# A change to a kernel

A Trainium2 kernel in Tile. Each change is traced through the code before it is run; then its result is given, and at the end why.

## The inputs

From the reference program:

~~~python
D_MODEL = 1024
BATCH = 1
SEQ = 256
DEPTH = 1
D_MIX = D_MODEL
D_CONV = D_MIX // 2
CONV_GROUPS = 8
D_GLA = D_MIX - D_CONV
GLA_HEADS = 4
HEAD_V = D_GLA // GLA_HEADS
HEAD_K = HEAD_V // 2
D_GLA_K = GLA_HEADS * HEAD_K
GATE_RANK = 16
GATE_NORMALIZER = 16.0
CHUNK = 64
D_FF = 2816
CONV_WIDTH = 3
EPS = 1e-6
SPLIT_SIZES = (D_CONV, D_CONV, D_CONV,
               D_GLA_K, D_GLA_K, D_GLA, D_GLA,
               GATE_RANK, GATE_RANK)
D_IN = sum(SPLIT_SIZES)
DEPTH_2 = 2
HEAD_DIM = 64
N_HEADS_TOTAL = D_MODEL // HEAD_DIM
N_HEADS_FOX = N_HEADS_TOTAL // 2
N_HEADS_SB = N_HEADS_TOTAL - N_HEADS_FOX
N_HEADS_SWA = N_HEADS_TOTAL
N_KV_SWA = max(1, N_HEADS_SWA // 8)
WINDOW = 128
Q_BLOCK = 128
ROPE_THETA = 500000.0
ROPE_DIM = HEAD_DIM // 4
D_FF_2 = ((8 * D_MODEL // 3 + 127) // 128) * 128
N_EXPERTS = 8
TOP_K = 2
D_FF_EXPERT = 7 * D_MODEL // 2
D_PLE = 256
LN_EPS = 1e-5
N_EVEN = (DEPTH_2 + 1) // 2
N_ODD = DEPTH_2 // 2
DEEPNORM_ALPHA = (2.0 * DEPTH_2) ** 0.25
def setup_inputs(seed=0):
    out = dict(first_inputs(seed))
    for name, value in second_inputs(seed + 1).items():
        if name != "x":
            out[name + "_2"] = value
    return out
def setup_inputs(seed=0):
    import zlib
    import numpy as np
    out = dict(_drawn_inputs(seed))
    spreads = {}
    factors = {'gate_bias_fwd': 3.655, 'gate_bias_bwd': 3.135, 'c_sinks_2': 7.821, 'router_b_2': 6.476}
    for name, (base, spread) in spreads.items():
        noise = np.random.default_rng([zlib.crc32(name.encode()), seed]).standard_normal(out[name].shape)
        drawn = base * np.exp(spread * noise) if base else spread * noise
        out[name] = jnp.asarray(drawn.astype(out[name].dtype))
    for name, factor in factors.items():
        out[name] = (out[name] * factor).astype(out[name].dtype)
    return out
~~~

## The kernel

This version passes the check below. Parts that the changes do not touch are left out, as marked.

~~~python
from contextlib import ExitStack
import numpy as np
import concourse.bass as bass
import concourse.tile as tile
from concourse import mybir
from concourse._compat import with_exitstack
F32 = mybir.dt.float32
F32R = mybir.dt.float32r
I32 = mybir.dt.int32
AF = mybir.ActivationFunctionType
ALU = mybir.AluOpType
AX = mybir.AxisListType
PSUM = bass.MemoryType.PSUM
P = 128
T = 256
D = 1024
NB = D // P
NFF = 2816 // P
NE = 8
# ... lines 20 to 22 left out
ALPHA = 4.0 ** 0.25
NEG = -1.0e30
GW = 2048
class Cols:
    def __init__(self):
        self.n = 0
        self.at = {}
    def add(self, name, n):
        self.at[name] = (self.n, self.n + n)
        self.n += n
# ... lines 33 to 57 left out
    def put(name, v):
        a, b = CONST.at[name]
        c[:, a:b] = v
# ... lines 61 to 106 left out
def _pack(w, cols, kg=4):
# ... lines 108 to 123 left out
def _pack_inputs(x):
    a = {k: np.asarray(v) for k, v in x.items()}
    s = np.zeros((P, SMALL.n), np.float32)
    def put(name, v):
        lo, hi = SMALL.at[name]
        s[:, lo:hi] = v
# ... lines 130 to 150 left out
    moe_gu = a["moe_w_gate_up_2"][0].reshape(NE, 2, 4, P, 2, 7, 512)
    moe_gu = cu(moe_gu.transpose(0, 5, 1, 4, 3, 2, 6)).reshape(NE * 28, P, GW)
# ... lines 153 to 155 left out
    pp = np.concatenate([_pack(a["ple_w_proj_2"][i], _units(0, 1024, 1024)) for i in range(2)])
    return {
        "xt": cu(a["x"][0].T.reshape(NB, P, T).transpose(1, 0, 2)),
        "x": cu(a["x"][0].reshape(2, P, D)),
        "rep": cu(np.stack([a["norm_mix_post"][0], a["norm_ffn_post"][0], a["ln_mix_g_2"][0], a["ln_mix_b_2"][0],
                            a["ln_ffn_g_2"][0], a["ln_ffn_b_2"][0], a["ln_mix_g_2"][1], a["ln_mix_b_2"][1],
                            a["ln_ffn_g_2"][1], a["ln_ffn_b_2"][1]])),
        "pt": cu(a["p_2"][:, 0].transpose(0, 2, 1).reshape(2, 2, P, T).transpose(0, 2, 1, 3)),
# ... lines 164 to 174 left out
        "c_qkv": _pack(a["c_w_qkv_2"][0], [[(1024, 1280)], [(0, 512)], [(512, 1024)]]),
        "c_out": _pack(a["c_w_out_2"][0], _units(0, 1024)),
        "ple_g": pe, "ple_p": pp,
        "moe_gu": moe_gu, "moe_dn": moe_dn,
    }
DUMP = None
@with_exitstack
# ... lines 182 to 188 stand in the diff
    st = ctx.enter_context(tc.tile_pool(name="st", bufs=2))
    gbctx = tc.tile_pool(name="gb", bufs=1, side="right")
    gbp = gbctx.__enter__()
    tctx = tc.tile_pool(name="tmp", bufs=3, side="right")
    tmp = tctx.__enter__()
    mmp = ctx.enter_context(tc.tile_pool(name="mmp", bufs=4, space=PSUM))
    atp = ctx.enter_context(tc.tile_pool(name="atp", bufs=4, space=PSUM))
    def dump(name, ap):
        if DUMP is not None and name in DUMP:
            nc.gpsimd.dma_start(DUMP[name], ap)
    def bank(name="at"):
        return atp.tile([P, 512], F32, name=name, tag="at")
    X = fix.tile([P, 2, D], F32, name="X")
    gb = gbp.tile([P, 2, D], F32, name="gb")
    ictx = tc.tile_pool(name="inp", bufs=1)
    inp = ictx.__enter__()
    yctx = tc.tile_pool(name="yp", bufs=1, side="right")
    yp = yctx.__enter__()
    xt = yp.tile([P, NB, T], F32, name="xt", tag="y2_h")
    cut = SMALL.at["w_fa"][0]
    small1 = tmp.tile([P, cut], F32, name="small1", bufs=1)
    small2 = fix.tile([P, SMALL.n - cut], F32, name="small2")
    cparts = {}
    def load_const(part, pool):
        a, b = CONST_PARTS[part]
        t = pool.tile([P, b - a], F32, name="cst_" + part)
        nc.scalar.dma_start(t, A["const"][:, a:b])
# ... lines 216 to 220 left out
    def load_gb(i, n, gb=gb):
        nc.sync.dma_start(gb[:, 0:n], A["rep"][i:i + n].unsqueeze(0).to_broadcast([P, n, D]))
# ... lines 223 to 225 left out
    def C(name):
        a, b = CONST.at[name]
        for part, (lo, hi) in CONST_PARTS.items():
            if lo <= a < hi:
                return cparts[part][:, a - lo:b - lo]
    def SM(name, k=None):
        a, b = SMALL.at[name]
        src, o = (small1, 0) if b <= cut else (small2, cut)
        return src[:, a - o:b - o] if k is None else src[:, a - o + k:a - o + k + 1]
    def load_masks(pool, names):
        a, b = MASK.at[names[0]][0], MASK.at[names[-1]][1]
        t = pool.tile([P, b - a], I32, name="msk")
        nc.scalar.dma_start(t, A["mask"][:, a:b])
        return {n: t[:, MASK.at[n][0] - a:MASK.at[n][1] - a] for n in names}
    ident, ones = C("ident"), C("ones")
    queue = [("w_in", g) for g in range(12)] + [("w_out", g) for g in (0, 2, 1, 3)]
    queue += [("w_up", g) for g in range(22)] + [("w_down", g) for g in range(12)]
    queue += [("ab_in", g) for g in range(12)] + [("ab_out", g) for g in (0, 2, 1, 3)]
    queue += [("ffn_gu", g) for g in range(22)] + [("ffn_dn", g) for g in range(12)]
    queue += [("ple_p", 0)] + [("ple_g", g) for g in range(4)]
    queue += [("c_qkv", g) for g in range(5)] + [("c_out", g) for g in (0, 2, 1, 3)]
    moe_queue = []
    for half in range(2):
        blocks = [(e, j) for e in range(4 * half, 4 * half + 4) for j in range(7)]
        for up, down in zip(blocks + [None], [None] + blocks):
            if up is not None:
# ... lines 252 to 270 stand in the diff
            self.stop = len(self.halves)
            self.fine = set()
            self.aside = set()
        def pool_of(self, i):
            if self.turn is None or i < self.turn[0]:
                return 0
            return 1 if (i - self.turn[1]) % (self.pools[0][1] + self.pools[1][1]) < self.pools[1][1] else 0
        def load(self):
            while len(self.raws) < self.cap:
                i = len(self.raws)
# ... lines 281 to 294 stand in the diff
                i, h = self.halves[n]
                self.load()
                hi = hlp.tile([P, GW // 2], F32R, name="wh")
                lo = hlp.tile([P, GW // 2], F32R, name="wl")
                step = GW // 8 if i in self.fine else GW // 2
                for c in range(0, GW // 2, step):
                    raw = self.raws[i][:, h * GW // 2 + c:h * GW // 2 + c + step]
                    S.activation(hi[:, c:c + step], raw, AF.Copy)
                    (nc.gpsimd if n in self.aside else V).tensor_tensor(
                        lo[:, c:c + step], raw, hi[:, c:c + step], op=ALU.subtract)
                self.parts.append((hi, lo))
                if n + 1 == len(self.halves) or self.halves[n + 1][0] != i:
# ... lines 307 to 312 stand in the diff
    class Granule:
        def __init__(self, stream, n):
            self.s, self.n = stream, n
        def get(self, h):
            self.s.split(self.n + h + 1 + AHEAD)
            return self.s.parts[self.n + h]
        def free(self, h):
            assert self.s.done == self.n + h
            self.s.done += 1
    main = Stream(queue, RAW)
    for n, key in enumerate(queue[1:], 1):
        if queue[n - 1][0] != key[0] and queue[n - 1][0] in ("w_out", "w_down", "ab_out", "ffn_dn", "c_out"):
            main.aside |= {main.first[n] + 1, main.first[n] + 3}
        if queue[n - 1][0] == "c_out" and key[0] != "c_out":
            main.aside |= {main.first[n] + i for i in range(4)}
    main.fine |= {0, 1, len(queue) - 6, len(queue) - 5}
    stream = [main]
    def granule(key):
        return stream[0].take(key)
    def mm3(o, lh, ll, rh, rl, start, stop):
        TE.matmul(o, lh, rl, start=start, stop=False)
        TE.matmul(o, lh, rh, start=False, stop=False)
        TE.matmul(o, ll, rh, start=False, stop=stop)
    class Split:
        def __init__(self, pool, n, name, tag=None):
            if isinstance(tag, tuple):
                self.h, self.l = (pool.tile([P, n, T], F32R, name=name, tag=t) for t in tag)
                return
            if tag is not None:
                both = pool.tile([P, n, 2, T], F32R, name=name, tag=tag)
                self.h, self.l = both[:, :, 0], both[:, :, 1]
                return
            self.h = pool.tile([P, n, T], F32R, name=name + "_h")
            self.l = pool.tile([P, n, T], F32R, name=name + "_l")
        def put(self, k, src, n=1, parts=slice(0, P)):
            dst_h, dst_l = self.h[parts, k:k + n], self.l[parts, k:k + n]
            S.activation(dst_h, src, AF.Copy)
            V.tensor_tensor(dst_l, src, dst_h, op=ALU.subtract)
    put_off = []
# ... lines 352 to 360 left out
    def proj(key, kb, a, evac, n=512):
        nm = n // P
        banks = [mmp.tile([P, 2, T], F32, name="mm") for _ in range((nm + 1) // 2)]
# ... lines 364 to 369 left out
        for half in range(0, nk, per):
# ... lines 371 to 386 left out
        for tt in range(2):
# ... lines 388 to 401 left out
    def proj_tok(key, kb, a, evac, u=0, pair=None):
        banks = [mmp.tile([P, 512], F32, name="mm") for _ in range(2)]
# ... lines 404 to 411 left out
    def proj_cross(key, a, evac):
        banks = [None, None]
        for u in range(2):
            banks[u] = [mmp.tile([P, 512], F32, name="mm") for _ in range(2)]
            yield from _tok([(granule(key), banks[u], 0, 4, u)], a, NB, evac)
        yield from _tok([(granule(key), banks[u], 4, 4, u) for u in range(2)], a, NB, evac)
    def run(*gens):
        for g in gens:
            for _ in g:
                pass
# ... lines 422 to 434 left out
    def rsqrt(v, n, which, name, scale=1.0, while_=None):
# ... lines 436 to 438 left out
        S.activation(y, v, AF.Sqrt, scale=4.0 * scale, bias=eps[:, which:which + 1])
# ... lines 440 to 448 left out
        V.scalar_tensor_tensor(y, t, 3.0, y, op0=ALU.add, op1=ALU.mult)
# ... lines 450 to 454 left out
        ps = bank()
# ... lines 456 to 460 left out
    class Sums:
# ... lines 462 to 464 left out
        def add(self, col, src, w):
            for tt in range(2):
                self.n += 1
                TE.matmul(self.ps[:, 2 * col + tt:2 * col + tt + 1], src[:, tt * P:tt * P + P], w,
                          start=(self.n == 1), stop=(self.n == 2 * self.total))
# ... lines 470 to 472 left out
    def sq_of(src, n=1):
# ... lines 474 to 478 left out
    def turn_in(tt, then, halves=(0, 1)):
        for h in halves:
            def turn(h=h):
# ... lines 482 to 492 left out
    def split_in(a, tt, halves=(0, 1)):
        turn_in(tt, split_half(a, tt), halves)
    class PreNorm:
# ... lines 496 to 500 left out
        def put(self, k, src, ts_=slice(0, T)):
            g = SM(self.g, k)
            S.activation(self.a.h[:, k, ts_], src, AF.Copy, scale=g)
            V.scalar_tensor_tensor(self.a.l[:, k, ts_], src, g, self.a.h[:, k, ts_], op0=ALU.mult, op1=ALU.subtract)
# ... lines 505 to 515 left out
        def sums(self):
# ... lines 517 to 527 left out
    def post_rms(row, pool, tag, then):
# ... lines 529 to 532 left out
        def evac(u, tt, ps):
            cs = slice(u * 512, u * 512 + 512)
# ... lines 535 to 537 left out
            if u == 1:
# ... lines 539 to 541 left out
                for q in range(2):
                    cs = slice(q * 512, q * 512 + 512)
# ... lines 544 to 548 left out
        S.activation(dst, src, AF.Copy, scale=w1)
# ... lines 550 to 559 left out
    with tc.tile_pool(name="gla", bufs=1, side="right") as gp, tc.tile_pool(name="gla2", bufs=2, side="right") as gp2:
# ... lines 561 to 574 left out
        V.tensor_tensor(wlr_l, wlr, wlr_h, op=ALU.subtract)
# ... lines 576 to 610 left out
        V.tensor_tensor(R2, R, R, op=ALU.mult)
# ... lines 612 to 614 left out
        for tt in range(2):
            pre = bank()
            TE.matmul(pre, lra[:, tt * P:tt * P + P], gaug, start=True, stop=True)
            t = gp2.tile([P, 512], F32, name="gt", tag="scm")
# ... lines 619 to 694 left out
        def head_out(h, sm_):
# ... lines 696 to 700 left out
            for d in range(2):
                for c in range(4):
# ... lines 703 to 705 left out
                    cs = slice(c * 64, c * 64 + 64)
# ... lines 707 to 724 left out
    with tc.tile_pool(name="mo", bufs=1, side="right") as mo:
# ... lines 726 to 746 left out
    with tc.tile_pool(name="cgv", bufs=2, side="right") as cgp:
        def conv_evac(j):
            got = {}
# ... lines 750 to 761 left out
        first = [mmp.tile([P, 512], F32, name="mm") for _ in range(2)]
# ... lines 763 to 779 left out
        for tt in range(2):
# ... lines 781 to 790 left out
    with tc.tile_pool(name="mo", bufs=1, side="right") as mo:
# ... lines 792 to 797 left out
    class LayerNorm:
        def __init__(self, row, then, gb=gb):
            if row is not None:
                load_gb(row, 2)
            sqrt_soon()
            self.then, self.gb = then, gb
            self.st = st.tile([P, 2, 2, 6], F32, name="ln_st")
        def evac(self, u, tt, ps):
            xs = X[:, tt, u * 512:u * 512 + 512]
            V.scalar_tensor_tensor(xs, xs, ALPHA, ps, op0=ALU.mult, op1=ALU.add)
            self.sums(u, tt)
        def sums(self, u, tt):
            V.bn_stats(self.st[:, tt, u], X[:, tt, u * 512:u * 512 + 512])
            if u == 1:
                self.scale(tt, self.mean(tt))
                self.then(tt)
        def mean(self, tt):
            mv = st.tile([P, 2], F32, name="ln_mv")
            V.bn_aggr(mv, self.st[:, tt])
            return rsqrt(mv[:, 1:2], 1, 1, "ln", while_=lambda: self.centre(tt, mv))
        def centre(self, tt, mv):
            for u in range(2):
                cs = slice(u * 512, u * 512 + 512)
                V.scalar_tensor_tensor(X[:, tt, cs], X[:, tt, cs], mv[:, 0:1], self.gb[:, 0, cs],
                                       op0=ALU.subtract, op1=ALU.mult)
        def scale(self, tt, r):
            for u in range(2):
                cs = slice(u * 512, u * 512 + 512)
                V.scalar_tensor_tensor(X[:, tt, cs], X[:, tt, cs], r, self.gb[:, 1, cs], op0=ALU.mult, op1=ALU.add)
    class Ple:
        def __init__(self, pool, p, pp):
            self.pool, self.p, self.pp = pool, p, pp
        def side(self):
            g = granule("ple_p")
            banks = [[mmp.tile([P, 512], F32, name="mm") for _ in range(2)] for _ in range(2)]
            for k in range(2):
                hi, lo = g.get(k)
                for u in range(2):
                    w = slice(u * 512, u * 512 + 512)
                    for tt in range(2):
                        ts_ = slice(tt * P, tt * P + P)
                        mm3(banks[u][tt], self.p.h[:, k, ts_], self.p.l[:, k, ts_], hi[:, w], lo[:, w],
                            start=(k == 0), stop=(k == 1))
                        if k == 1:
                            S.activation(self.pp[:, tt, w], banks[u][tt], AF.Copy)
                    if u == 1:
                        g.free(k)
                    flush_once()
                    yield
        def gate(self, a, then):
            def evac(u, tt, ps):
                cs = slice(u * 512, u * 512 + 512)
                t = self.pool.tile([P, 512], F32, name="sg", tag="sg", bufs=2)
                S.activation(t, ps, AF.Sigmoid)
                V.tensor_tensor(t, t, self.pp[:, tt, cs], op=ALU.mult)
                V.tensor_tensor(X[:, tt, cs], X[:, tt, cs], t, op=ALU.add)
                then(u, tt)
            for u in range(2):
                yield from proj_tok("ple_g", NB, a, evac, u, pair=0)
# ... lines 857 to 870 left out
    with tc.tile_pool(name="att", bufs=1, side="right") as ap_, tc.tile_pool(name="att2", bufs=3, side="right") as aw:
# ... lines 872 to 894 left out
        V.tensor_tensor(wfa_l, wfa, wfa_h, op=ALU.subtract)
# ... lines 896 to 903 left out
        S.activation(ft, ft, AF.Exp, scale=-1.0)
        S.activation(ft, ft, AF.Ln, bias=1.0)
        V.tensor_scalar(lfT, pf[:8, :T], b_f, 0.0, op0=ALU.add, op1=ALU.min)
        V.tensor_tensor(lfT, lfT, ft, op=ALU.subtract)
# ... lines 908 to 910 left out
        pt = bank()
        for tt in range(2):
# ... lines 913 to 950 left out
        def turned(h, e):
            pt = bank()
# ... lines 953 to 1017 left out
        ln = LayerNorm(2, lambda tt: split_in(a, tt))
# ... lines 1019 to 1032 left out
    with tc.tile_pool(name="cgv", bufs=2, side="right") as cgp:
        u0 = hid.tile([P, 2, T], F32, name="u0")
        def evac_first(u, tt, ps):
            S.activation(u0[:, tt], ps[:, 0:T], AF.Silu)
            V.tensor_tensor(u0[:, tt], u0[:, tt], ps[:, T:], op=ALU.mult)
            if tt == 1:
                def back():
                    pb = atp.tile([P, 2, T], F32, name="ub", tag="at")
# ... lines 1041 to 1044 left out
                put_off.append(back)
        run(proj_tok("ffn_gu", NB, a, evac_first, pair=0))
        for j in range(1, 11):
# ... lines 1048 to 1054 left out
            run(proj("ffn_gu", NB, a, evac))
    with tc.tile_pool(name="ple", bufs=1) as pl:
        pt = pl.tile([P, 2, T], F32, name="pt")
        nc.scalar.dma_start(pt, A["pt"][0])
        pts = Split(pl, 2, "pts")
        pts.put(0, pt, 2)
        ple = Ple(pl, pts, pl.tile([P, 2, D], F32, name="pp"))
        a = Split(inp, NB, "a")
        ln = LayerNorm(4, lambda tt: split_in(a, tt))
# ... lines 1064 to 1069 stand in the diff
        dump("x4", X)
        a2 = Split(hid2, NB, "a2")
        run(ple.gate(a, lambda u, tt: split_in(a2, tt, (u,))))
        flush()
    a = a2
    dump("x5", X)
# ... lines 1076 to 1087 stand in the diff
    onesb = fix.tile([P, P], BF, name="onesb")
    V.tensor_copy(strib, C("stri"))
    V.tensor_copy(onesb, ones)
    with tc.tile_pool(name="swa", bufs=1, side="right") as ap_, tc.tile_pool(name="swa2", bufs=3, side="right") as aw:
        load_const("swa", ap_)
        qT = ap_.tile([P, NB, T], F32, name="qT", tag="qT")
        kT = ap_.tile([P, 2, T], F32, name="kT")
        vT = ap_.tile([P, T], F32, name="vT")
        vt = ap_.tile([P, 2, P], F32, name="vt")
        def rope(dst, n):
            pr = bank()
            TE.matmul(pr[:, :n * T], C("rot"), dst, start=True, stop=True)
            t = aw.tile([P, n, T], F32, name="rt", bufs=1)
            V.tensor_tensor(t, pr[:, :n * T].rearrange("p (n t) -> p n t", n=n),
                            C("sin").unsqueeze(1).to_broadcast([P, n, T]), op=ALU.mult)
            V.tensor_tensor(dst, dst, C("cos").unsqueeze(1).to_broadcast([P, n, T]), op=ALU.mult)
            V.tensor_tensor(dst, dst, t, op=ALU.add)
        def evac_kv(j, ps):
            S.activation(kT[:, 0], ps[:, 0], AF.Copy)
            S.activation(vT, ps[:, 1], AF.Copy)
            def more():
                rope(kT[:, 0:1], 1)
                pv = bank()
                for tt in range(2):
                    TE.transpose(pv[:, tt * P:tt * P + P], vT[:, tt * P:tt * P + P], ident)
                S.activation(vt, pv[:, :T].rearrange("p (a b) -> p a b", a=2), AF.Copy)
                def swap():
                    pk = bank()
# ... lines 1116 to 1138 left out
        def swa_values(h, w):
# ... lines 1140 to 1145 left out
            if r == 1:
                src = po[kv * 64:kv * 64 + 64]
                for i in range(2):
                    o_.put(blk, src[:, i:i + 1], 1, slice(i * 64, i * 64 + 64))
        o_ = Split(hid2, NB, "a2")
        xT = []
        wrg = fix.tile([P, 64], F32, name="wrg")
        wrb = fix.tile([P, 64], F32, name="wrb")
        rg = fix.tile([P, 8], F32, name="rg")
        rb = fix.tile([P, 8], F32, name="rb")
        def router():
            w8 = SM("w_router").rearrange("p (k e) -> p k e", e=8)
            for o, v in ((wrg, "ln_r_g"), (wrb, "ln_r_b")):
                V.tensor_tensor(o.rearrange("p (k e) -> p k e", e=8), w8,
                                SM(v).unsqueeze(2).to_broadcast([P, 8, 8]), op=ALU.mult)
            def sums():
                ps = bank()
                TE.matmul(ps[:, 0:64], ones, wrg, start=True, stop=False)
                TE.matmul(ps[:, 64:128], ones, wrb, start=False, stop=True)
                V.tensor_reduce(rg, ps[:, 0:64].rearrange("p (k e) -> p e k", e=8), axis=AX.X, op=ALU.add)
                V.tensor_reduce(rb, ps[:, 64:128].rearrange("p (k e) -> p e k", e=8), axis=AX.X, op=ALU.add)
                V.tensor_scalar(rg, rg, -1.0, None, op0=ALU.mult)
                V.tensor_tensor(rb, rb, SM("b_router"), op=ALU.add)
            put_off.append(sums)
        router()
        class RoutedNorm(LayerNorm):
            def sums(self, u, tt):
                V.bn_stats(self.st[:, tt, u], X[:, tt, u * 512:u * 512 + 512])
                if not xT:
                    xT.append(ap_.tile([P, NB, T], F32, name="xT", tag="qT"))
                def then(h, ps):
# ... lines 1177 to 1216 stand in the diff
        def fill():
            count[0] += 1
            if count[0] <= 10:
                F.step(1)
                if count[0] == 10:
                    flush()
            elif count[0] > 26 and count[0] <= 34:
                F2.step(1)
        pipelined(16, swa_scores, turned, swa_values, fill)
# ... lines 1226 to 1259 stand in the diff
                V.tensor_scalar(oh, place, n, None, op0=ALU.is_equal)
                V.tensor_tensor(t8, oh, lg, op=ALU.mult)
                V.tensor_reduce(m, t8, axis=AX.X, op=ALU.add)
            V.tensor_tensor(m2, m2, m1, op=ALU.subtract)
            S.activation(m2, m2, AF.Exp)
            V.tensor_scalar(ga, m2, 1.0, None, op0=ALU.add)
            V.reciprocal(ga, ga)
            V.tensor_tensor(m2, m2, ga, op=ALU.mult)
# ... lines 1268 to 1292 stand in the diff
                self.rk, self.e, self.xg = rk, e, xg
                self.cs = slice((e % 2) * P, (e % 2) * P + P)
                self.hts, self.py = [], []
                self.gT = mw.tile([P, T], F32R, name="gT")
                self.gs = mw.tile([P, 1], F32, name="gslot")
            def gates(self):
                e, rk = self.e, self.rk
                gt_ = mw.tile([P, 2, P], F32, name="gtok", bufs=1)
                for tt in range(2):
                    V.tensor_scalar(gt_[:, tt], iota, rk[:, tt, e:e + 1], sel8[:, tt, e:e + 1],
                                    op0=ALU.is_equal, op1=ALU.mult)
                def turn():
                    pt = bank()
                    for tt in range(2):
                        TE.matmul(pt[:, T:T + 1], gt_[:, tt], comb[:, tt, e:e + 1], start=(tt == 0), stop=(tt == 1))
                    pt2 = bank()
                    for tt in range(2):
                        TE.transpose(pt2[:, tt * P:tt * P + P], gt_[:, tt], ident)
                    S.activation(self.gs, pt[:, T:T + 1], AF.Copy)
                    S.activation(self.gT, pt2[:, :T], AF.Copy)
                put_off.append(turn)
            def up(self, j, before=iter(()), soon=False):
                pg = mmp.tile([P, 512], F32, name="mm")
                pu = mmp.tile([P, 512], F32, name="mm")
                for kh in range(2):
                    if kh == 1:
                        run(before)
                    for ps in (pg, pu):
                        g = granule("moe_gu")
                        for half in range(2):
                            hi, lo = g.get(half)
                            for k in range(2):
                                kk, w = 4 * kh + 2 * half + k, slice(k * 512, k * 512 + 512)
                                mm3(ps, self.xg[:, kk, 0, self.cs], self.xg[:, kk, 1, self.cs], hi[:, w], lo[:, w],
                                    start=(kk == 0), stop=(kk == 7))
# ... lines 1328 to 1334 stand in the diff
                    V.tensor_tensor(sg, sg, pu, op=ALU.mult)
                    put_off.append(turn)
                def turn():
                    pt = bank()
                    for q in range(4):
                        TE.transpose(pt[:, q * P:q * P + P], sg[:, q * P:q * P + P], ident)
                    if soon:
                        split(pt)
                    else:
                        put_off.append(lambda: split(pt))
                def split(pt):
                    hh = mh.tile([P, 4, P], F32R, name="hh")
                    hl = mh.tile([P, 4, P], F32R, name="hl_")
                    pv = pt.rearrange("p (a b) -> p a b", a=4)
                    S.activation(hh, pv, AF.Copy)
                    V.tensor_tensor(hl, pv, hh, op=ALU.subtract)
                    self.hts.append((hh, hl))
                if soon:
                    act()
                else:
                    put_off.append(act)
            def down(self, j, after=iter(())):
                if not self.py:
                    self.py = [bank(), bank()]
                for q in range(2):
                    g = granule("moe_dn")
                    for half in range(2):
                        hi, lo = g.get(half)
                        kk = 2 * q + half
                        hh, hl = self.hts[j]
                        for n in range(2):
                            w = slice(n * 512, n * 512 + 512)
                            mm3(self.py[n], hh[:, kk], hl[:, kk], hi[:, w], lo[:, w],
                                start=(j == 0 and kk == 0), stop=(j == 6 and kk == 3))
# ... lines 1369 to 1375 stand in the diff
                    yh = mh.tile([P, 4, P], F32R, name="hh").rearrange("p a b -> p (a b)")
                    yl = mh.tile([P, 4, P], F32R, name="hl_").rearrange("p a b -> p (a b)")
                    S.activation(yh, self.py[n], AF.Copy, scale=self.gs)
                    V.scalar_tensor_tensor(yl, self.py[n], self.gs, yh, op0=ALU.mult, op1=ALU.subtract)
                    ys.append((yh, yl))
                def scatter():
                    for tt in range(2):
                        for u in range(2):
                            ps = bank()
# ... lines 1385 to 1398 stand in the diff
                ex = Expert(rk, e, xg)
                ex.up(0, coming)
                if before is not None:
# ... lines 1402 to 1425 stand in the diff
            stream[0] = Stream(moe_queue, RAW)
            V.tensor_scalar(R8["rank2"], rank, -float(P), None, op0=ALU.add)
            for half in range(2):
                experts(R8["rank2"], half)
                flush()
# ... lines 1431 to 1460 stand in the diff
    from concourse.bass_utils import run_bass_kernel_spmd as _run
    packed = _pack_inputs(inputs)
    nc = _bacc.Bacc("TRN2", target_bir_lowering=False, num_devices=1)
    arrays, A = {}, {}
    for name, a in packed.items():
        a = np.ascontiguousarray(a)
        arrays[f"in_{name}_dram"] = a
        A[name] = nc.dram_tensor(f"in_{name}_dram", a.shape, mybir.dt.from_np(a.dtype), kind="ExternalInput").ap()
    out = nc.dram_tensor("out_0_dram", (2, P, D), F32, kind="ExternalOutput").ap()
    with _tile.TileContext(nc) as tc:
        block_kernel(tc, A, out)
    r = _run(nc, [arrays], core_ids=[0])
    got = r.results[0]["out_0_dram"]
    return np.ascontiguousarray(got).reshape(1, T, D)
~~~

## The check

Each version is built for the chip and then run in the instruction-level simulator with its race detector on. The run must end, and the outputs must be finite and agree with the reference within bounds. A version can fail by a data race, a semaphore race, a deadlock, NaN or inf, wrong values, a read of memory that it has not written, or a refusal by the build. The simulator fills memory that was never written with NaN and refuses most reads of bytes that still belong to an earlier tile. Tile gives a tile its slot at its first write; tiles of one tag take their slots in the order in which the code first writes them, while other ready work may be reordered; a deadlock over slots is found when the kernel is built. The race detector takes semaphore waits and drains, with what follows from them, as order. Queue order serves between TensorE's matmuls and transposes, except in the row-tile case below; on another engine it does not order a compute instruction's write after an earlier compute instruction's read, whatever the distance. It also counts as data races, when nothing orders them, two engines on one PSUM bank and 32-partition quadrant, reads included; two matmuls from different row tiles of one tiling mode into one bank and quadrant; and two Pool instructions in which different Q7 cores both read or both write the same 16 partitions, the cores being counted from each operand's start partition. A wait on an engine's compute instruction covers its earlier compute instructions. Most reads of SBUF or PSUM bytes last written under another tensor's name are refused, padding included.

## Change 1, to the kernel above

~~~diff
--- before.py
+++ after.py
@@ -182,7 +182,7 @@
 def block_kernel(ctx: ExitStack, tc: tile.TileContext, A: dict, out: bass.AP):
     nc = tc.nc
     V, S, TE = nc.vector, nc.scalar, nc.tensor
-    RAW, MORE, HALVES, AHEAD = 5, 8, 4, 3
+    RAW, MORE, HALVES, AHEAD = 5, 9, 4, 3
     fix = ctx.enter_context(tc.tile_pool(name="fix", bufs=1))
     rawp = ctx.enter_context(tc.tile_pool(name="raw", bufs=RAW))
     hlp = ctx.enter_context(tc.tile_pool(name="hl", bufs=HALVES))
@@ -252,19 +252,21 @@
                 moe_queue += [("moe_gu", up[0] * 28 + 4 * up[1] + g) for g in range(4)]
             if down is not None:
                 moe_queue += [("moe_dn", down[0] * 14 + 2 * down[1] + g) for g in range(2)]
-    moe_at = len(queue)
-    queue += moe_queue + [("ple_p", 1)] + [("ple_g", g) for g in range(4, 8)]
+    queue += moe_queue[:6] + [("rep", 6)] + moe_queue[6:]
+    queue += [("rep", 8), ("room", 0), ("ple_p", 1)] + [("ple_g", g) for g in range(4, 8)]
     short = {("w_down", 5), ("w_down", 11), ("ffn_dn", 5), ("ffn_dn", 11)}
     class Stream:
         def __init__(self, queue, depth):
             self.q, self.at, self.raws, self.used = queue, 0, [], {}
             self.halves = []
             for i, kg in enumerate(queue):
-                self.halves += [(i, 0)] if kg in short else [(i, 0), (i, 1)]
+                if kg[0] not in ("rep", "room"):
+                    self.halves += [(i, 0)] if kg in short else [(i, 0), (i, 1)]
             self.first = {}
             for n, (i, h) in enumerate(self.halves):
                 self.first.setdefault(i, n)
             self.parts, self.done, self.whole = [], 0, 0
+            self.hold = len(queue)
             self.pools = [(rawp, depth)]
             self.turn = None
             self.cap = len(queue)
@@ -281,14 +283,20 @@
                 n = self.pool_of(i)
                 pool, bufs = self.pools[n]
                 used = self.used.setdefault(n, [])
-                if len(used) >= bufs and used[-bufs] >= self.whole:
+                if len(used) >= bufs and used[-bufs] >= min(self.whole, self.hold):
                     return
                 used.append(i)
                 raw = pool.tile([P, GW], F32, name="raw")
                 key, g = self.q[i]
                 w = GW // 2 if (key, g) in short else GW
-                nc.sync.dma_start(raw[:, :w], A[key][g][:, :w])
+                if key == "rep":
+                    load_gb(g, 2, raw.rearrange("p (n d) -> p n d", n=2))
+                elif key != "room":
+                    nc.sync.dma_start(raw[:, :w], A[key][g][:, :w])
                 self.raws.append(raw)
+        def other(self, item):
+            self.load()
+            return self.raws[self.q.index(item)].rearrange("p (n d) -> p n d", n=2)
         def split(self, upto):
             while len(self.parts) < min(upto, self.stop) and len(self.parts) - self.done < HALVES:
                 n = len(self.parts)
@@ -307,6 +315,8 @@
                     self.whole = i + 1
                 self.load()
         def take(self, key):
+            while self.q[self.at][0] in ("rep", "room"):
+                self.at += 1
             assert self.q[self.at][0] == key, (self.q[self.at], key)
             self.at += 1
             return Granule(self, self.first[self.at - 1])
@@ -1064,6 +1074,7 @@
         for u in range(2):
             run(proj_tok("ffn_dn", NFF, h_, ln.evac, u, pair=4 if u else None))
         hctx.__exit__(None, None, None)
+        gbctx.__exit__(None, None, None)
         hctx = tc.tile_pool(name="hid2", bufs=1, side="right")
         hid2 = hctx.__enter__()
         run(ple.side())
@@ -1076,12 +1087,15 @@
     ictx.__exit__(None, None, None)
     rawx = ctx.enter_context(tc.tile_pool(name="rawx", bufs=MORE))
     main.pools.append((rawx, MORE))
-    main.turn = (len(main.raws), moe_at + len(moe_queue) // 2)
+    main.turn = (len(main.raws), queue.index(("moe_gu", 4 * 28)))
+    main.hold = queue.index(("rep", 6))
     main.cap = main.turn[1] + MORE
     main.stop = main.first[main.turn[1]]
     load_const("moe", fix)
     R8 = {n: fix.tile([P, 2, 8], F32, name=n) for n in ("lg", "place", "sel8", "comb", "rank", "rank2")}
     lg, place, sel8, comb, rank = (R8[n] for n in ("lg", "place", "sel8", "comb", "rank"))
+    cnt = fix.tile([P, 1], F32, name="cnt")
+    cnti = fix.tile([P, 1], I32, name="cnti")
     BF = mybir.dt.bfloat16
     selb = fix.tile([P, 2, 8], BF, name="selb")
     strib = fix.tile([P, P], BF, name="strib")
@@ -1177,40 +1191,51 @@
                     S.activation(xT[0][:, 4 * h:4 * h + 4, tt * P:tt * P + P], ps, AF.Copy)
                 turn_in(tt, then, (u,))
                 if u == 1:
-                    put_off.append(lambda: put_off.append(lambda: self.logits(tt)))
                     mv = st.tile([P, 2], F32, name="ln_mv")
                     V.bn_aggr(mv, self.st[:, tt])
                     r = rsqrt(mv[:, 1:2], 1, 1, "ln")
-                    self.todo.append((tt, mv, r))
-                    if tt == 0:
-                        put_off.append(lambda: self.centre(0, mv))
-                        put_off.append(lambda: self.scale(0, r))
-            def logits(self, tt):
-                lp = bank()
+                    put_off.append(lambda: put_off.append(lambda: self.logits(tt, mv, r)))
+                    put_off.append(lambda: self.norm(tt, mv, r))
+            def norm(self, tt, mv, r):
+                for u in range(2):
+                    cs = slice(u * 512, u * 512 + 512)
+                    V.tensor_scalar(X[:, tt, cs], X[:, tt, cs], mv[:, 0:1], r, op0=ALU.subtract, op1=ALU.mult)
+            def logits(self, tt, mv, r):
+                lp = mmp.tile([P, 512], F32, name="mm")
                 for k in range(NB):
                     TE.matmul(lp[:, 0:8], xT[0][:, k, tt * P:tt * P + P], wrg[:, k * 8:k * 8 + 8],
                               start=(k == 0), stop=(k == NB - 1))
-                self.lps.append(lp)
-            def route(self):
-                for (tt, mv, r), lp in zip(self.todo, self.lps):
-                    l = lg[:, tt]
-                    V.scalar_tensor_tensor(l, rg, mv[:, 0:1], lp[:, 0:8], op0=ALU.mult, op1=ALU.add)
-                    V.scalar_tensor_tensor(l, l, r, rb, op0=ALU.mult, op1=ALU.add)
-                ge = st.tile([P, 2, 8, 8], F32, name="rt_ge", bufs=1)
-                gt = st.tile([P, 2, 8, 8], F32, name="rt_gt", bufs=1)
-                for tt in range(2):
-                    l = lg[:, tt]
-                    other, own = l.unsqueeze(1).to_broadcast([P, 8, 8]), l.unsqueeze(2).to_broadcast([P, 8, 8])
-                    V.tensor_tensor(ge[:, tt], other, own, op=ALU.is_ge)
-                    V.tensor_tensor(gt[:, tt], other, own, op=ALU.is_gt)
-                before = C("before").rearrange("p (a b) -> p a b", a=8).unsqueeze(1).to_broadcast([P, 2, 8, 8])
-                V.tensor_tensor(ge, ge, before, op=ALU.mult)
+                put_off.append(lambda: self.route(tt, mv, r, lp))
+            def route(self, tt, mv, r, lp):
+                l = lg[:, tt]
+                V.scalar_tensor_tensor(l, rg, mv[:, 0:1], lp[:, 0:8], op0=ALU.mult, op1=ALU.add)
+                V.scalar_tensor_tensor(l, l, r, rb, op0=ALU.mult, op1=ALU.add)
+                ge = st.tile([P, 8, 8], F32, name="rt_ge", bufs=1)
+                gt = st.tile([P, 8, 8], F32, name="rt_gt", bufs=1)
+                other, own = l.unsqueeze(1).to_broadcast([P, 8, 8]), l.unsqueeze(2).to_broadcast([P, 8, 8])
+                V.tensor_tensor(ge, other, own, op=ALU.is_ge)
+                V.tensor_tensor(gt, other, own, op=ALU.is_gt)
+                V.tensor_tensor(ge, ge, C("before").rearrange("p (a b) -> p a b", a=8), op=ALU.mult)
                 V.tensor_tensor(gt, gt, ge, op=ALU.max)
-                V.tensor_reduce(place, gt, axis=AX.X, op=ALU.add)
-                V.tensor_scalar(selb, place, 1.5, None, op0=ALU.is_lt)
-                V.tensor_scalar(sel8, place, 1.5, None, op0=ALU.is_lt)
-        ln = RoutedNorm(6, None)
-        ln.todo, ln.lps = [], []
+                V.tensor_reduce(place[:, tt], gt, axis=AX.X, op=ALU.add)
+                V.tensor_scalar(selb[:, tt], place[:, tt], 1.5, None, op0=ALU.is_lt)
+                V.tensor_scalar(sel8[:, tt], place[:, tt], 1.5, None, op0=ALU.is_lt)
+                if tt == 0:
+                    put_off.append(lambda: ranks(0))
+        def ranks(tt):
+            pk = mmp.tile([P, 512], F32, name="mm")
+            if tt == 0:
+                TE.matmul(pk[:, 0:8], strib, selb[:, 0], start=True, stop=True)
+            else:
+                TE.matmul(pk[:, 0:8], onesb, selb[:, 0], start=True, stop=False)
+                TE.matmul(pk[:, 0:8], strib, selb[:, 1], start=False, stop=False)
+                TE.matmul(pk[:, 8:16], onesb, selb[:, 0], start=False, stop=False)
+                TE.matmul(pk[:, 8:16], onesb, selb[:, 1], start=False, stop=True)
+            V.tensor_copy(rank[:, tt], pk[:, 0:8])
+            if tt == 1:
+                V.tensor_reduce(cnt, pk[:, 8:16], axis=AX.X, op=ALU.max)
+                V.tensor_copy(cnti, cnt)
+        ln = RoutedNorm(None, None)
         F = Fill(proj("c_qkv", NB, a, evac_q(1)))
         count = [0]
         F2 = Fill(proj_cross("c_out", o_, ln.evac))
@@ -1226,34 +1251,12 @@
         F2.drain()
         dump("o2", o_.h)
         flush()
-        ln.route()
-        ln.centre(1, ln.todo[1][1])
-        ln.scale(1, ln.todo[1][2])
     hctx.__exit__(None, None, None)
-    gbctx.__exit__(None, None, None)
-    dump("x6", X)
     with tc.tile_pool(name="moe", bufs=1, side="right") as mp, tc.tile_pool(name="moe2", bufs=2, side="right") as mw, \
             tc.tile_pool(name="moeh", bufs=3, side="right") as mh:
-        XH = mp.tile([P, 2, D], F32R, name="XH")
-        XL = mp.tile([P, 2, D], F32R, name="XL")
-        pk = bank()
-        TE.matmul(pk[:, 0:8], strib, selb[:, 0], start=True, stop=False)
-        TE.matmul(pk[:, 8:16], onesb, selb[:, 0], start=False, stop=False)
-        TE.matmul(pk[:, 8:16], strib, selb[:, 1], start=False, stop=False)
-        TE.matmul(pk[:, 16:24], onesb, selb[:, 0], start=False, stop=False)
-        TE.matmul(pk[:, 16:24], onesb, selb[:, 1], start=False, stop=True)
-        V.tensor_copy(rank, pk[:, 0:16].rearrange("p (t h) -> p t h", t=2))
-        for tt in range(2):
-            for kh in range(2):
-                cs = slice(kh * 512, kh * 512 + 512)
-                S.activation(XH[:, tt, cs], X[:, tt, cs], AF.Copy)
-                (V if kh else nc.gpsimd).tensor_tensor(XL[:, tt, cs], X[:, tt, cs], XH[:, tt, cs], op=ALU.subtract)
+        Y = mp.tile([P, 2, D], F32, name="Y")
         iota = C("iota")
-        cnt = mp.tile([P, 1], F32, name="cnt")
-        cnti = mp.tile([P, 1], I32, name="cnti")
         def gates():
-            V.tensor_reduce(cnt, pk[:, 16:24], axis=AX.X, op=ALU.max)
-            V.tensor_copy(cnti, cnt)
             oh1, oh2, t8 = (mp.tile([P, 2, 8], F32, name=n) for n in ("oh1", "oh2", "t8"))
             m1, m2, ga = (mp.tile([P, 2, 1], F32, name=n) for n in ("m1", "m2", "ga"))
             for oh, m, n in ((oh1, m1, 0.0), (oh2, m2, 1.0)):
@@ -1268,25 +1271,48 @@
             V.tensor_tensor(oh1, oh1, ga.to_broadcast([P, 2, 8]), op=ALU.mult)
             V.tensor_tensor(oh2, oh2, m2.to_broadcast([P, 2, 8]), op=ALU.mult)
             V.tensor_tensor(comb, oh1, oh2, op=ALU.add)
-            nc.gpsimd.tensor_scalar(X, X, ALPHA, None, op0=ALU.mult)
-        def gather(rk, ep):
-            oh = mw.tile([P, 2, 2, P], F32R, name="oh")
-            for i in range(2):
-                for tt in range(2):
+            gain = main.other(("rep", 6))
+            for tt in range(2):
+                nc.gpsimd.tensor_tensor(Y[:, tt], X[:, tt], gain[:, 0], op=ALU.mult)
+                nc.gpsimd.tensor_tensor(Y[:, tt], Y[:, tt], gain[:, 1], op=ALU.add)
+            main.hold = len(queue)
+            touched.clear()
+        touched = {0}
+        def gather(rk, ep, wait=None):
+            oh = mw.tile([P, 2, 2, P], F32, name="oh", bufs=1)
+            xg = mp.tile([P, NB, 2, T], F32R, name="xg", tag="xg")
+            def slots(tt):
+                for i in range(2):
                     e = 2 * ep + i
                     V.tensor_scalar(oh[:, tt, i], iota, rk[:, tt, e:e + 1], sel8[:, tt, e:e + 1],
                                     op0=ALU.is_equal, op1=ALU.mult)
-            xg = mp.tile([P, NB, 2, T], F32R, name="xg", tag="xg")
-            for k in range(NB):
-                ps = atp.tile([P, 2, T], F32, name="xgp", tag="at")
-                for n, src in enumerate((XH, XL)):
-                    for tt in range(2):
-                        TE.matmul(ps[:, n], src[:, tt, k * P:k * P + P], oh[:, tt].rearrange("p a b -> p (a b)"),
-                                  start=(n == 0 and tt == 0), stop=(n == 1 and tt == 1))
-                if k % 2:
-                    V.tensor_copy(xg[:, k], ps)
+            def products(ps, b, tt):
+                for i in range(2):
+                    k = 2 * b + i
+                    TE.matmul(ps[:, i], X[:, tt, k * P:k * P + P], oh[:, tt].rearrange("p a b -> p (a b)"),
+                              start=(tt == 0 and i == 0), stop=(tt == 1 and i == 1))
+            def room():
+                return atp.tile([P, 2, T], F32, name="xgp", tag="at")
+            slots(0)
+            if wait is not None:
+                banks = [room() for _ in range(4)]
+                for b in range(4):
+                    products(banks[b], b, 0)
+                wait()
+            slots(1)
+            for b in range(4):
+                if wait is None:
+                    ps = room()
+                    products(ps, b, 0)
                 else:
-                    S.activation(xg[:, k], ps, AF.Copy)
+                    ps = banks[b]
+                products(ps, b, 1)
+                v = mw.tile([P, 2, T], F32, name="v", tag="sg")
+                for i in range(2):
+                    S.activation(v[:, i], ps[:, i], AF.Identity, scale=SM("ln_r_g", 2 * b + i),
+                                 bias=SM("ln_r_b", 2 * b + i))
+                S.activation(xg[:, 2 * b:2 * b + 2, 0], v, AF.Copy)
+                V.tensor_tensor(xg[:, 2 * b:2 * b + 2, 1], v, xg[:, 2 * b:2 * b + 2, 0], op=ALU.subtract)
                 yield xg
         class Expert:
             def __init__(self, rk, e, xg):
@@ -1328,7 +1354,6 @@
                             g.free(half)
                         flush_once()
                         next(before, None)
-                        next(before, None)
                 sg = mw.tile([P, 512], F32, name="sg")
                 def act():
                     S.activation(sg, pg, AF.Silu)
@@ -1369,7 +1394,6 @@
                         g.free(half)
                     flush_once()
                     next(after, None)
-                    next(after, None)
             def finish(self, last=None):
                 ys = []
                 for n in range(2):
@@ -1385,14 +1409,18 @@
                             cs = slice(u * 512, u * 512 + 512)
                             for n, y in enumerate(ys[u]):
                                 TE.matmul(ps, self.gT[:, tt * P:tt * P + P], y, start=(n == 0), stop=(n == 1))
-                            V.tensor_tensor(X[:, tt, cs], X[:, tt, cs], ps, op=ALU.add)
+                            if not touched:
+                                V.scalar_tensor_tensor(Y[:, tt, cs], Y[:, tt, cs], ALPHA, ps, op0=ALU.mult, op1=ALU.add)
+                            else:
+                                V.tensor_tensor((Y if last is None else X)[:, tt, cs], Y[:, tt, cs], ps, op=ALU.add)
                             if last is not None:
                                 last(u, tt)
+                    touched.add(0)
                 put_off.append(scatter)
-        def experts(rk, half, end=None):
+        def experts(rk, half, wait=None, end=None):
             ep = 2 * half
-            coming = gather(rk, ep)
-            for _ in range(4):
+            coming = gather(rk, ep, wait)
+            for _ in range(2):
                 xg = next(coming)
             before = None
             for e in range(4 * half, 4 * half + 4):
@@ -1402,24 +1430,26 @@
                     before.down(6)
                     before.finish()
                 ex.gates()
+                if e % 4 == 3 and end is not None:
+                    end.load()
                 for j in range(1, 7):
                     ex.up(j, soon=(j == 6 and e % 4 == 3))
                     if j == 6 and e % 4 == 1:
                         coming = gather(rk, ep + 1)
                         got = []
-                        ex.down(5, (got.append(next(coming)) for _ in range(4)))
+                        ex.down(5, (got.append(next(coming)) for _ in range(2)))
                         xg = got[0]
-                    elif j == 6 and e % 4 == 3 and end is not None:
-                        last, after = end()
-                        ex.down(5, after)
-                        run(after)
                     else:
                         ex.down(j - 1)
                 before = ex
-            before.down(6)
-            before.finish(last if end is not None else None)
+            if end is None:
+                before.down(6)
+                before.finish()
+            else:
+                before.down(6, end.split_p())
+                before.finish(end.norm().sums)
         put_off.append(gates)
-        experts(rank, 0)
+        experts(rank, 0, lambda: ranks(1))
         flush()
         most = nc.values_load(cnti[0:1, 0:1], min_val=0, max_val=T)
         with tc.If(most > P):
@@ -1431,30 +1461,32 @@
         stream[0] = main
         main.cap, main.stop = len(queue), len(main.halves)
         main.load()
-        tail = []
-        def end():
-            gb = mp.tile([P, 2, D], F32, name="gb", tag="XH")
-            load_gb(8, 2, gb)
-            pt = mw.tile([P, 2, T], F32, name="pt", tag="sg")
-            nc.gpsimd.dma_start(pt, A["pt"][1])
-            pts = Split(mw, 2, "pts", ("oh", "oh"))
-            tail.append(Ple(mw, pts, mp.tile([P, 2, D], F32, name="pp", tag="XL")))
-            def split_p():
-                pts.put(0, pt, 2)
+        class End:
+            def load(self):
+                self.pt = mw.tile([P, 2, T], F32, name="pt", tag="oh", bufs=1)
+                nc.gpsimd.dma_start(self.pt, A["pt"][1])
+                self.a = None
+            def split_p(self):
+                pts = Split(mw, 2, "pts", ("sg", "sg"))
+                self.ple = Ple(mw, pts, main.other(("room", 0)))
                 yield
-            def split_tail(tt):
-                if len(tail) == 1:
-                    tail.append(Split(mp, NB, "a", "xg"))
-                split_in(tail[1], tt)
-            return LayerNorm(None, split_tail, gb).sums, split_p()
-        experts(rank, 1, end)
+                pts.put(0, self.pt, 2)
+                yield
+            def norm(self):
+                def split(tt):
+                    if self.a is None:
+                        self.a = Split(mp, NB, "a", "xg")
+                    split_in(self.a, tt)
+                return LayerNorm(None, split, main.other(("rep", 8)))
+        end = End()
+        experts(rank, 1, end=end)
         def out_half(u, tt):
             cs = slice(u * 512, u * 512 + 512)
             nc.sync.dma_start(out[tt, :, cs], X[:, tt, cs])
-        run(tail[0].side())
-        while len(tail) == 1:
+        run(end.ple.side())
+        while end.a is None:
             flush_once()
-        run(tail[0].gate(tail[1], out_half))
+        run(end.ple.gate(end.a, out_half))
 def kernel(**inputs):
     import concourse.bacc as _bacc
     import concourse.tile as _tile
~~~

### Trace

**Step 1. Hunks in order.**
- `MORE` goes from 8 to 9: one more 8 KiB `rawx` slot.
- `queue` gains ("rep",6), ("rep",8) and ("room",0). `Stream` leaves them out of `halves`, adds `hold`, loads gains into raw tiles, adds `other`, and `take` skips the items.
- `gbctx` closes before `hid2` opens.
- `turn`, `hold`, `cnt` and `cnti` are set after `rawx` opens.
- `RoutedNorm`: X becomes (x−mean)·r without gain. `logits` and `ranks` use tag `mm`. `route` runs per token tile.
- MoE: `XH`/`XL` go and `Y` comes. `gather` is an fp32 product on X, two k blocks to a bank, and its gain goes on at evacuation. `scatter` goes to Y, and the last one to X.
- The tail becomes `End`: `pt` on tag `oh`, `pts` on `sg`, `pp` in the room tile, the final LayerNorm's gains in the rep 8 tile.

**Step 2. Pool order and space.** In the version before, `gb` closed directly after `hid2`, which opens where the new exit stands, so nothing else lay above `gb` on the right. `ln.evac` calls `scale` directly, so the reads of `gb` by `LayerNorm(4)` are traced before the exit. `RoutedNorm(None, None)` no longer uses `gb`. In the SWA phase: +8 KiB raw, −8 KiB `gb`, `rt_ge`/`rt_gt` −512 B, two tiny tiles added. In MoE: +8 raw, −16 `XH`/`XL`, +8 `Y`, −2 because `oh` has one buffer. No growth.

**Step 3. Slot cycle.** `(i - turn[1]) % 14 < 9` gives nine in `rawx`, five in `rawp`. Half 1 has 28·6 = 168 granules at offsets 0..167. Offsets 0..8 are loaded before the `If` (cap `turn[1] + MORE`), all in `rawx`, so the `If`'s own stream on `rawp` meets none of them. Offsets 168 (rep 8), 169 (room), 170 (ple_p) and 171..174 (ple_g) are residues 0..6, all `rawx`. The load test at 174 looks at the ninth back, offset 160, split long before.

**Step 4. Is the room tile a slot deadlock?** It has no DMA. Its first write is `S.activation(self.pp...)` in `side`, so its slot is taken after those of ple_p and ple_g. Together with rep 8 that makes seven live tiles in nine slots, and the older tiles need only their splits. The slot is free, and `pp` is fully written before `gate` reads it.

**Step 5. Does rep 6 survive?** It is item 6 of the MoE part. `min(self.whole, self.hold)` with `hold` equal to its index stops its slot being given away in the bookkeeping. `gates` is the first entry of `put_off` after the flush, so it runs at the first `flush_once` of `up(0)`. With 14 slots item 6 is loaded by then, and `other` finds it. `gates` reads it and then restores `hold`. `first[n]` for `aside` is asked only of n whose predecessor is a w_out-like key; c_out is followed by moe_gu, not rep, so no KeyError.

**Step 6. Order inside RoutedNorm.** For u = 1 `turn_in` queues the transpose of raw X, then the wrapper for `logits`, then `norm`. The transposes are traced before `norm` writes X, so Tile sees the write after read. The evacuation to `xT` lies ahead of `logits`, since `logits` is appended by the wrapper at a later turn. The body of `turn_in` is left out; the version before relied on the same nesting for `logits`. `mv[:, 0:1]` and `r` are [P,1] fp32, two pointer scalars of one dtype.

**Step 7. Tag `mm`.** `proj_cross` holds four banks, all the slots. `logits(0)` is queued only after `evac(1, 0)`, so some evacuation is already traced. That evacuation depends only on earlier matmuls; `lp` therefore waits without a cycle, and `route` releases it.

**Step 8. `ranks`.** For tt = 1 the first matmul starts the bank. Columns 8:16 follow with `start=False`; the Trainium skill's PSUM page says a clear bit makes a matmul overwrite, so the count begins fresh. Sums: rank 1 = ones·sel0 + strict·sel1, count = ones·(sel0 + sel1). `selb[:, 1]` is written in `route(1)`, drained by the flush before the MoE block. `cnti` is written before `values_load`.

**Step 9. `gather`.** Bank [P,2,256] fp32 is 2048 B. Matmuls per bank: (tt0,i0) start, (tt0,i1), (tt1,i0), (tt1,i1) stop. One start clears the bank, i1 overwrites and tt1 adds. The first call holds all four `at` banks; only `gates`, which needs no bank, is in `put_off` until `run(before)` at kh = 1 ends the gather. Two yields fill k = 0..3, which kh = 0 reads; the rest precede kh = 1. In `down(5)` one `next` per q gives two, so `got[0]` exists.

**Step 10. Values.** Features lie on partitions, so `SM("ln_r_g", k)` [P,1] is the right gain; the same name scales `w_router`. Both columns were read in SWA, so they stand in a live tile. An unfilled slot now carries the bias instead of 0, but `gT` and `gs` are zero there. `Y` is X·g+b; the first scatter multiplies all four quarters by ALPHA, since `touched.add` follows the loop. Later ones add, the `If`'s included. X stays unchanged for the gathers until the last scatter writes Y+ps there. Both operands of the gather's matmul are fp32.

**Step 11. Tags `sg` and `oh`.** `v` is read at once, beside at most one expert `sg`. `pt` takes `oh` at e = 7, after the last gather ended in e = 6's `up(0)`. `pts` takes both `sg` slots in `down(6)`, after `soon=True` put the last `sg`'s transpose into an earlier flush. `down(6)` makes two `next` calls: the first makes `pts` and `ple`, the second does `put`. `gate`'s `sg` tiles come after `side` has read `pts`.

**Step 12. Engines.** The Pool operations in `gates` use SBUF only, all starting at partition 0, and Tile adds their waits. `Identity` with pointer scale and bias is the affine form the ScalarE page describes.

**Step 13. Weighing.** No fault was found. The riskiest new access is the gain read in `gates` from a recycled raw slot, closed by `min(self.whole, self.hold)`; next is the late-written room tile, closed by seven live tiles in nine slots. The forecast is a pass; the residual doubt is in unseen helper lines.

Verdict before the run: it passes the check (chance of passing: 80 in 100).

### Result

The version passed the check.

## Why change 1 passed

A near version read memory that it had not written, or went out of bounds:

~~~text
RuntimeError: Attempt to read data for sbuf tensor rank_6812 (id: 839) accessed memory that's uninitialized
~~~

From that version to this one:

~~~diff
--- before.py
+++ after.py
@@ -1221,4 +1221,6 @@
                 V.tensor_scalar(selb[:, tt], place[:, tt], 1.5, None, op0=ALU.is_lt)
                 V.tensor_scalar(sel8[:, tt], place[:, tt], 1.5, None, op0=ALU.is_lt)
+                if tt == 0:
+                    put_off.append(lambda: ranks(0))
         def ranks(tt):
             pk = mmp.tile([P, 512], F32, name="mm")
~~~

The place where the near version broke was `rank[:, 0]`. The change splits the old single copy `V.tensor_copy(rank, pk[:, 0:16]...)` into `V.tensor_copy(rank[:, tt], pk[:, 0:8])`, one call per token tile. `ranks(1)` is run by `wait()` inside `gather` and, of `rank`, writes only `rank[:, 1]`. Before that call, `slots(0)` already reads `rk[:, tt, e:e + 1]` with tt = 0.

The line that keeps it right is `put_off.append(lambda: ranks(0))` under `if tt == 0:` in `route`. It is queued after `selb[:, 0]` is written, and `flush()` stands between the SWA work and the MoE block.

The near version lacks just those two lines. `ranks(0)` is then never called, half of `rank` stays unwritten, and the message says that a read of tensor `rank_6812` met uninitialized memory. The message does not print the reading instruction; likely it is the `tensor_scalar` of `slots(0)`. The deciding rule comes from the checker and the message: most reads of never-written bytes are refused, this one included.

On a chip. No chip run of this version is shown, and a pass in the simulator leaves that open.

The trace in hindsight. The trace missed the write that the near version lacks, however. Step 8 is nearest: it follows tt = 1 and `cnti`, but does not ask who writes `rank[:, 0]`, nor does step 9 for its first `slots(0)`. Recounts hold: 28·6 = 168 granules, ninth back from offset 174 is 160, seven live tiles in nine slots, 2048 B a bank. The pass settles for this run the doubts over the held gain tile and the late-written room tile. Step 6 rests on the left-out body of `turn_in`; steps 5 and 8 rest on the left-out flush helpers.

To carry over. When one whole-tensor write is split into per-index calls made at different places, list each index with the call that writes it and check that every call is issued before the first read of that index.
